# Stick-breaking attention recast as sigmoid products, with its pipeline across the engines reordered, and the token limit for the gathered MoE path

A Trainium2 kernel in raw Bass, reviewed for correctness before it was run.

## The reference

~~~python
import math
import jax, jax.numpy as jnp
from jax import lax
import numpy as np
D_MODEL = 1024
BATCH = 1
SEQ = 256
DEPTH = 2
HEAD_DIM = 128
QBLOCK = 128
A_HEADS = 4
A_KV_RANK = 256
IDX_HEADS = 4
IDX_DIM = 64
DSA_TOPK = 256
B_HEADS = 4
CMP_LEN = 32
CMP_STRIDE = 16
SEL_BLOCK = 64
N_SEL = 8
WINDOW = 512
C_HEADS = 8
NUM_BUCKETS = 32
MAX_DISTANCE = 128
D_FF = 2816
N_EXPERTS = 8
TOP_K = 2
EXPERT_FF = 3584
RMS_EPS = 1e-6
NEG_BIG = -1e30
N_EVEN = (DEPTH + 1) // 2
N_ODD = DEPTH // 2
EVEN_SPLITS = (A_HEADS * HEAD_DIM, A_KV_RANK, IDX_HEADS * IDX_DIM, IDX_DIM, IDX_HEADS,
               B_HEADS * HEAD_DIM, 6 * HEAD_DIM, 3 * B_HEADS)
EVEN_IN = sum(EVEN_SPLITS)
MIX_EVEN = (A_HEADS + B_HEADS) * HEAD_DIM
MIX_ODD = C_HEADS * HEAD_DIM
kernel_name = 'hybrid_dsa_nsa_stickbreak_moe'
def rmsnorm(x, g):
    xf = x.astype(jnp.float32)
    y = xf * lax.rsqrt(jnp.mean(xf * xf, axis=-1, keepdims=True) + RMS_EPS)
    return (y * g.astype(jnp.float32)).astype(x.dtype)
def rel_bucket(dist):
    n = jnp.maximum(dist, 0)
    max_exact = NUM_BUCKETS // 2
    large = max_exact + (jnp.log(jnp.maximum(n, 1).astype(jnp.float32) / max_exact)
                         / math.log(MAX_DISTANCE / max_exact)
                         * (NUM_BUCKETS - max_exact)).astype(jnp.int32)
    large = jnp.minimum(large, NUM_BUCKETS - 1)
    return jnp.where(n < max_exact, n, large)
def masked_softmax(logits, mask):
    lf = jnp.where(mask, logits.astype(jnp.float32), NEG_BIG)
    return jnp.where(mask, jax.nn.softmax(lf, axis=-1), 0.0)
def to_blocks(a, nb):
    return jnp.moveaxis(a.reshape((a.shape[0], nb, QBLOCK) + a.shape[2:]), 1, 0)
def from_blocks(a):
    nb, b, qb = a.shape[:3]
    return jnp.moveaxis(a, 0, 1).reshape((b, nb * qb) + a.shape[3:])
def gather_rows(table, idx):
    return jax.vmap(lambda tb, ii: tb[ii])(table, idx)
def swiglu(h, wg, wu, wd):
    return (jax.nn.silu(h @ wg) * (h @ wu)) @ wd
def even_mixer(h, w_in, kv_norm, w_uk, w_uv, cmp_pos, cmp_w1, cmp_w2, w_out, rel_bias):
    b, s, _ = h.shape
    nb = s // QBLOCK
    offs = [int(o) for o in np.cumsum(EVEN_SPLITS)[:-1]]
    a_q, a_lat, i_q, i_k, i_w, b_q, b_kv, b_g = jnp.split(h @ w_in, offs, axis=-1)
    a_q = a_q.reshape(b, s, A_HEADS, HEAD_DIM)
    c_kv = rmsnorm(a_lat, kv_norm)
    a_k = c_kv @ w_uk
    a_v = c_kv @ w_uv
    i_q = i_q.reshape(b, s, IDX_HEADS, IDX_DIM)
    i_w = i_w * (IDX_HEADS ** -0.5)
    b_q = b_q.reshape(b, s, B_HEADS, HEAD_DIM)
    b_kv = b_kv.reshape(b, s, 6, HEAD_DIM)
    ck_raw, cv_raw, sk, sv, wk, wv = [b_kv[:, :, j] for j in range(6)]
    b_g = jax.nn.sigmoid(b_g.reshape(b, s, 3, B_HEADS))
    n_cmp = (s - CMP_LEN) // CMP_STRIDE + 1
    cmp_start = jnp.arange(n_cmp, dtype=jnp.int32) * CMP_STRIDE
    cmp_tok = cmp_start[:, None] + jnp.arange(CMP_LEN, dtype=jnp.int32)[None, :]
    cmp_end = cmp_start + CMP_LEN - 1
    def compress(kv, j):
        blk = kv[:, cmp_tok] + cmp_pos[j]
        hid = jax.nn.gelu(blk.reshape(b, n_cmp, CMP_LEN * HEAD_DIM) @ cmp_w1[j])
        return hid @ cmp_w2[j]
    ck = compress(ck_raw, 0)
    cv = compress(cv_raw, 1)
    n_sb = s // SEL_BLOCK
    n_sel = min(N_SEL, n_sb)
    sb_start = jnp.arange(n_sb, dtype=jnp.int32) * SEL_BLOCK
    overlap = ((cmp_start[:, None] < sb_start[None, :] + SEL_BLOCK)
               & (cmp_start[:, None] + CMP_LEN > sb_start[None, :])).astype(jnp.float32)
    sk_blocks = sk.reshape(b, n_sb, SEL_BLOCK, HEAD_DIM)
    sv_blocks = sv.reshape(b, n_sb, SEL_BLOCK, HEAD_DIM)
    blk_ids = jnp.arange(n_sb, dtype=jnp.int32)
    sel_off = jnp.arange(SEL_BLOCK, dtype=jnp.int32)
    pad = jnp.zeros((b, WINDOW, HEAD_DIM), wk.dtype)
    wk_pad = jnp.concatenate([pad, wk], axis=1)
    wv_pad = jnp.concatenate([pad, wv], axis=1)
    win_off = jnp.arange(WINDOW + QBLOCK, dtype=jnp.int32)
    k_dsa = min(DSA_TOPK, s // 4)
    key_pos = jnp.arange(s, dtype=jnp.int32)
    bias_a = rel_bias[:, :A_HEADS]
    bias_b = rel_bias[:, A_HEADS:]
    scale = HEAD_DIM ** -0.5
    idx_scale = IDX_DIM ** -0.5
    def block_fn(args):
        qi, qa, iq, iw, qb, g = args
        t = qi * QBLOCK + jnp.arange(QBLOCK, dtype=jnp.int32)
        isc = jax.nn.relu(jnp.einsum('bqhd,bsd->bqhs', iq, i_k) * idx_scale)
        isc = jnp.einsum('bqhs,bqh->bqs', isc, iw).astype(jnp.float32)
        isc = jnp.where(key_pos[None, None, :] <= t[None, :, None], isc, -jnp.inf)
        _, sel_a = lax.top_k(isc, k_dsa)
        ka = gather_rows(a_k, sel_a)
        va = gather_rows(a_v, sel_a)
        la = (jnp.einsum('bqhd,bqkd->bhqk', qa, ka) * scale
              + jnp.moveaxis(bias_a[rel_bucket(t[None, :, None] - sel_a)], -1, 1))
        pa = masked_softmax(la, (sel_a <= t[None, :, None])[:, None])
        oa = jnp.einsum('bhqk,bqkd->bqhd', pa, va)
        lc = (jnp.einsum('bqhd,bnd->bhqn', qb, ck) * scale
              + jnp.moveaxis(bias_b[rel_bucket(t[:, None] - cmp_end[None, :])], -1, 0))
        pc = masked_softmax(lc, (cmp_end[None, :] <= t[:, None])[None, None])
        oc = jnp.einsum('bhqn,bnd->bqhd', pc, cv)
        imp = jnp.einsum('bhqn,nm->bqm', pc, overlap)
        cur = t // SEL_BLOCK
        forced = ((blk_ids[None, :] == 0) | (blk_ids[None, :] == cur[:, None])
                  | (blk_ids[None, :] == cur[:, None] - 1))
        imp = jnp.where(forced[None], jnp.inf,
                        jnp.where(blk_ids[None, None, :] > cur[None, :, None], -jnp.inf, imp))
        _, sel_b = lax.top_k(imp, n_sel)
        ks = gather_rows(sk_blocks, sel_b).reshape(b, QBLOCK, n_sel * SEL_BLOCK, HEAD_DIM)
        vs = gather_rows(sv_blocks, sel_b).reshape(b, QBLOCK, n_sel * SEL_BLOCK, HEAD_DIM)
        tok = (sel_b[..., None] * SEL_BLOCK + sel_off).reshape(b, QBLOCK, n_sel * SEL_BLOCK)
        ls = (jnp.einsum('bqhd,bqkd->bhqk', qb, ks) * scale
              + jnp.moveaxis(bias_b[rel_bucket(t[None, :, None] - tok)], -1, 1))
        ps = masked_softmax(ls, (tok <= t[None, :, None])[:, None])
        osel = jnp.einsum('bhqk,bqkd->bqhd', ps, vs)
        kw = lax.dynamic_slice_in_dim(wk_pad, qi * QBLOCK, WINDOW + QBLOCK, axis=1)
        vw = lax.dynamic_slice_in_dim(wv_pad, qi * QBLOCK, WINDOW + QBLOCK, axis=1)
        wpos = qi * QBLOCK - WINDOW + win_off
        dist = t[:, None] - wpos[None, :]
        lw = (jnp.einsum('bqhd,bkd->bhqk', qb, kw) * scale
              + jnp.moveaxis(bias_b[rel_bucket(dist)], -1, 0))
        pw = masked_softmax(lw, ((wpos[None, :] >= 0) & (dist >= 0) & (dist < WINDOW))[None, None])
        ow = jnp.einsum('bhqk,bkd->bqhd', pw, vw)
        ob = (g[:, :, 0, :, None] * oc + g[:, :, 1, :, None] * osel
              + g[:, :, 2, :, None] * ow)
        o = jnp.concatenate([oa, ob], axis=2).reshape(b, QBLOCK, MIX_EVEN)
        return o.astype(h.dtype)
    xs = (jnp.arange(nb, dtype=jnp.int32), to_blocks(a_q, nb), to_blocks(i_q, nb),
          to_blocks(i_w, nb), to_blocks(b_q, nb), to_blocks(b_g, nb))
    o = from_blocks(lax.map(block_fn, xs))
    return o @ w_out
def odd_mixer(h, w_qkv, w_out):
    b, s, _ = h.shape
    nb = s // QBLOCK
    q, k, v = jnp.split(h @ w_qkv, 3, axis=-1)
    q = q.reshape(b, s, C_HEADS, HEAD_DIM)
    k = k.reshape(b, s, C_HEADS, HEAD_DIM)
    v = v.reshape(b, s, C_HEADS, HEAD_DIM)
    key_pos = jnp.arange(s, dtype=jnp.int32)
    scale = HEAD_DIM ** -0.5
    def block_fn(args):
        qi, qb = args
        t = qi * QBLOCK + jnp.arange(QBLOCK, dtype=jnp.int32)
        z = jnp.einsum('bqhd,bshd->bhqs', qb, k).astype(jnp.float32) * scale
        strict = key_pos[None, :] < t[:, None]
        log_1m = jnp.where(strict, jax.nn.log_sigmoid(-z), 0.0)
        after = lax.cumsum(log_1m, axis=3, reverse=True) - log_1m
        a = jnp.where(strict, jnp.exp(jax.nn.log_sigmoid(z) + after), 0.0)
        o = jnp.einsum('bhqs,bshd->bqhd', a, v)
        return o.reshape(b, QBLOCK, MIX_ODD).astype(h.dtype)
    o = from_blocks(lax.map(block_fn, (jnp.arange(nb, dtype=jnp.int32), to_blocks(q, nb))))
    return o @ w_out
def moe_swiglu(h, w_router, w_gate, w_up, w_down):
    logits = (h @ w_router).astype(jnp.float32)
    top_v, top_i = lax.top_k(logits, TOP_K)
    top_w = jax.nn.softmax(top_v, axis=-1)
    gates = jnp.sum(jax.nn.one_hot(top_i, N_EXPERTS, dtype=jnp.float32) * top_w[..., None], axis=-2)
    gates = gates.astype(h.dtype)
    y = jnp.zeros_like(h)
    for e in range(N_EXPERTS):
        y = y + gates[..., e:e + 1] * swiglu(h, w_gate[e], w_up[e], w_down[e])
    return y
def setup_inputs(seed: int = 0) -> dict:
    key = jax.random.key(seed)
    ks = jax.random.split(key, 32)
    f32 = jnp.float32
    def nrm(k, shape, scale):
        return jax.random.normal(k, shape, f32) * scale
    def gain(k, shape):
        return 1.0 + 0.02 * jax.random.normal(k, shape, f32)
    hd = HEAD_DIM
    return {
        'x': nrm(ks[0], (BATCH, SEQ, D_MODEL), 1.0),
        'rel_bias': nrm(ks[1], (NUM_BUCKETS, A_HEADS + B_HEADS), 0.2),
        'ev_norm_mix': gain(ks[2], (N_EVEN, D_MODEL)),
        'ev_w_in': nrm(ks[3], (N_EVEN, D_MODEL, EVEN_IN), D_MODEL ** -0.5),
        'ev_kv_norm': gain(ks[4], (N_EVEN, A_KV_RANK)),
        'ev_w_uk': nrm(ks[5], (N_EVEN, A_KV_RANK, hd), A_KV_RANK ** -0.5),
        'ev_w_uv': nrm(ks[6], (N_EVEN, A_KV_RANK, hd), A_KV_RANK ** -0.5),
        'ev_cmp_pos': nrm(ks[7], (N_EVEN, 2, CMP_LEN, hd), 0.02),
        'ev_cmp_w1': nrm(ks[8], (N_EVEN, 2, CMP_LEN * hd, hd), (CMP_LEN * hd) ** -0.5),
        'ev_cmp_w2': nrm(ks[9], (N_EVEN, 2, hd, hd), hd ** -0.5),
        'ev_w_out': nrm(ks[10], (N_EVEN, MIX_EVEN, D_MODEL), MIX_EVEN ** -0.5),
        'ev_norm_ffn': gain(ks[11], (N_EVEN, D_MODEL)),
        'ev_w_gate': nrm(ks[12], (N_EVEN, D_MODEL, D_FF), D_MODEL ** -0.5),
        'ev_w_up': nrm(ks[13], (N_EVEN, D_MODEL, D_FF), D_MODEL ** -0.5),
        'ev_w_down': nrm(ks[14], (N_EVEN, D_FF, D_MODEL), D_FF ** -0.5),
        'od_norm_mix': gain(ks[15], (N_ODD, D_MODEL)),
        'od_w_qkv': nrm(ks[16], (N_ODD, D_MODEL, 3 * MIX_ODD), D_MODEL ** -0.5),
        'od_w_out': nrm(ks[17], (N_ODD, MIX_ODD, D_MODEL), MIX_ODD ** -0.5),
        'od_norm_ffn': gain(ks[18], (N_ODD, D_MODEL)),
        'od_w_router': nrm(ks[19], (N_ODD, D_MODEL, N_EXPERTS), D_MODEL ** -0.5),
        'od_w_gate': nrm(ks[20], (N_ODD, N_EXPERTS, D_MODEL, EXPERT_FF), D_MODEL ** -0.5),
        'od_w_up': nrm(ks[21], (N_ODD, N_EXPERTS, D_MODEL, EXPERT_FF), D_MODEL ** -0.5),
        'od_w_down': nrm(ks[22], (N_ODD, N_EXPERTS, EXPERT_FF, D_MODEL), EXPERT_FF ** -0.5),
        'final_norm': gain(ks[23], (D_MODEL,)),
    }
def reference(x, rel_bias, ev_norm_mix, ev_w_in, ev_kv_norm, ev_w_uk, ev_w_uv, ev_cmp_pos,
              ev_cmp_w1, ev_cmp_w2, ev_w_out, ev_norm_ffn, ev_w_gate, ev_w_up, ev_w_down,
              od_norm_mix, od_w_qkv, od_w_out, od_norm_ffn, od_w_router, od_w_gate, od_w_up,
              od_w_down, final_norm):
    for layer in range(DEPTH):
        i = layer // 2
        if layer % 2 == 0:
            x = x + even_mixer(rmsnorm(x, ev_norm_mix[i]), ev_w_in[i], ev_kv_norm[i], ev_w_uk[i],
                               ev_w_uv[i], ev_cmp_pos[i], ev_cmp_w1[i], ev_cmp_w2[i], ev_w_out[i],
                               rel_bias)
            x = x + swiglu(rmsnorm(x, ev_norm_ffn[i]), ev_w_gate[i], ev_w_up[i], ev_w_down[i])
        else:
            x = x + odd_mixer(rmsnorm(x, od_norm_mix[i]), od_w_qkv[i], od_w_out[i])
            x = x + moe_swiglu(rmsnorm(x, od_norm_ffn[i]), od_w_router[i], od_w_gate[i],
                               od_w_up[i], od_w_down[i])
    return rmsnorm(x, final_norm)
_drawn_inputs = setup_inputs
def setup_inputs(seed=0):
    import zlib
    import numpy as np
    out = dict(_drawn_inputs(seed))
    spreads = {}
    factors = {'ev_kv_norm': 8.0,
     'ev_cmp_pos': 4.459,
     'od_norm_ffn': 2.718,
     'final_norm': 8.401,
     'od_norm_mix': 3.641}
    for name, (base, spread) in spreads.items():
        noise = np.random.default_rng([zlib.crc32(name.encode()), seed]).standard_normal(out[name].shape)
        drawn = base * np.exp(spread * noise) if base else spread * noise
        out[name] = __import__('jax').numpy.asarray(drawn.astype(out[name].dtype))
    for name, factor in factors.items():
        out[name] = (out[name] * factor).astype(out[name].dtype)
    return out
~~~

## The kernel before

This version passed the check below.

Parts that the change does not touch are left out, as marked.

~~~python
from contextlib import ExitStack
import numpy as np
import concourse.bass as bass
from concourse import mybir
F32 = mybir.dt.float32
F32R = mybir.dt.float32r
ALU = mybir.AluOpType
ACT = mybir.ActivationFunctionType
AX = mybir.AxisListType
P = 128
SEQ = 256
D = 1024
KD = D // P
T = SEQ // P
HD = 128
AH = BH = 4
CH = 8
RANK = 256
IDX_DIM = 64
NB = 32
MAX_DIST = 128
CMP_LEN, CMP_STRIDE = 32, 16
NCMP = (SEQ - CMP_LEN) // CMP_STRIDE + 1
NCP = NCMP + 1
TOPK = min(256, SEQ // 4)
FF = 2816
EFF = 3584
NE = 8
EPS = 1e-6
NEG = -1e30
UNSEEN = -1e38
TAKEN = -3e38
SCALE = HD ** -0.5
W = 512
O_AQ = 0
O_LAT = O_AQ + AH * HD
O_IQ = O_LAT + RANK
O_IK = O_IQ + 4 * IDX_DIM
O_IW = O_IK + IDX_DIM
O_BQ = O_IW + 4
O_KV = O_BQ + BH * HD
O_BG = O_KV + 6 * HD
UNIT = 2048
R = 6
H = 3
FFN_CHUNKS = [(f, min(W, FF - f)) for f in range(0, FF, W)]
MOE_CHUNKS = [(f, min(W, EFF - f)) for f in range(0, EFF, W)]
# ... lines 48 to 77 left out
def build(nc, x_d, rel_bias, ev_norm_mix, ev_w_in, ev_kv_norm, ev_w_uk, ev_w_uv, ev_cmp_pos, ev_cmp_w1,
# ... lines 79 to 89 left out
    U_CMP = len(units)
# ... lines 91 to 93 left out
    U_WO = [0, 0]
# ... lines 95 to 99 left out
    U_FFN = len(units)
# ... lines 101 to 110 left out
    U_QKV = len(units)
# ... lines 112 to 116 left out
    U_MOE = len(units)
    moe_order = ffn_order(MOE_CHUNKS)
    PER = len(moe_order)
# ... lines 120 to 136 left out
    diag_d = nc.dram_tensor("bias_by_distance", [CH, SEQ + P], F32).ap()
    with ExitStack() as ctx:
        def sb(name, shape, dt=F32):
            return ctx.enter_context(nc.sbuf_tensor(name, shape, dt))
        def sem(name):
            return ctx.enter_context(nc.semaphore(name))
# ... lines 143 to 208 left out
        ps = ctx.enter_context(nc.psum_tensor("ps", [P, 8, W], F32))
# ... lines 210 to 269 left out
        logits_ready = sem("logits_ready")
        exps_done = sem("exps_done")
        probs_ready = sem("probs_ready")
        probT_done = sem("probT_done")
        probT_copied = sem("probT_copied")
        pv_done = sem("pv_done")
        oT_hi_ready = sem("oT_hi_ready")
        oT_ready = sem("oT_ready")
        x_added = sem("x_added")
        silu_done = sem("silu_done")
        h_done = sem("h_done")
        hT_done = sem("hT_done")
        hT_hi_ready = sem("hT_hi_ready")
        hT_ready = sem("hT_ready")
        z_done = sem("z_done")
        log_done = sem("log_done")
        soft_done = sem("soft_done")
        soft_masked = sem("soft_masked")
        stick_arg = sem("stick_arg")
        stick_exp = sem("stick_exp")
        stick_masked = sem("stick_masked")
        wr_hi_ready = sem("wr_hi_ready")
        wr_ready = sem("wr_ready")
        logit_done = sem("logit_done")
        router_max = sem("router_max")
        router_exp = sem("router_exp")
        y_added = sem("y_added")
        iota_ready = sem("iota_ready")
        ones_ready = sem("ones_ready")
        xs_hi_ready = sem("xs_hi_ready")
        xs_lo_ready = sem("xs_lo_ready")
        picks_ready = sem("picks_ready")
        places_done = sem("places_done")
        count_ready = sem("count_ready")
        place_ready = sem("place_ready")
# ... lines 305 to 324 left out
        BATCH = [("dsa", 0), ("dsa", 1), ("sel", 0), ("win", 0), ("cmp", 0), ("sel", 1), ("win", 1), ("cmp", 1)]
        GROUP = [0, 1, 2, 2, 2, 3, 3, 3]
        NBATCH = len(BATCH)
        def keys(b):
            kind, t = BATCH[b]
            return P * (t + 1) if kind != "cmp" else (NCMP - CMP_STRIDE // 2 if t == 0 else NCMP)
        def key_bias(b):
            kind, t = BATCH[b]
            heads = slice(0, AH) if kind == "dsa" else slice(AH, AH + BH)
            if kind == "cmp":
                first = P * (1 - t) + CMP_LEN - 1
                return bias_kT[:, heads, first:first + CMP_STRIDE * (keys(b) - 1) + 1:CMP_STRIDE]
            return bias_kT[:, heads, P * (1 - t):P * (1 - t) + keys(b)]
        def logit_tile(b, n):
            return work[:, b % 2, :].rearrange("p (h s) -> p h s", h=4)[:, :, 0:n]
        def prob_tile(b, n):
            return work[:, 2 + b % 2, :].rearrange("p (h s) -> p h s", h=4)[:, :, 0:n]
        def score_psum(first, n):
            return ps[:, first:first + 2, :].rearrange("p a (h s) -> p (a h) s", s=SEQ)[:, :, 0:n]
        STICK = [(1, 0), (1, 1), (0, 0), (0, 1)]
        NSTICK = len(STICK)
        def unit(ring, n):
            a, b = shape_of(n)
            return ring[:, n % (R if ring is raw else H), 0:a * b]
        def unit3(ring, n):
            a, b = shape_of(n)
            return unit(ring, n).rearrange("p (a b) -> p a b", a=a)
        GB = bounds(MOE_CHUNKS)
        NC = len(MOE_CHUNKS)
        def few(eng):
            eng.wait_ge(count_ready, 1)
            return eng.value_load(most_i[0:1, 0:1], min_val=0, max_val=SEQ) <= 8
        @block.sync
        def _(sp):
            for n, (pieces, a, b) in enumerate(units):
                if n >= R:
                    sp.wait_ge(lo_ready, n - R + 1)
                for src, d, cnt in pieces:
                    sp.dma_start(unit3(raw, n)[:, :, d:d + cnt], src).then_inc(raw_landed[n % R], 16)
            with sp.Fori(0, NE) as e:
                for i, (kind, c, q) in enumerate(moe_order):
                    n = U_MOE + i
                    sp.wait_ge(lo_ready, at(n - R + 1, e, PER))
                    if kind == "down":
                        src = moe_down[bass.ds(e, 1), c, :, 2 * q:2 * q + 2, :].rearrange("e p j n -> (e p) j n")
                    else:
                        view = moe_gate if kind == "gate" else moe_up
# ... lines 372 to 378 left out
        def row_to_all(row):
            return bass.AP(tensor=row.tensor, offset=row.offset, ap=[[0, P], [1, row.shape[0]]])
        @block.gpsimd
        def _(pool):
            pool.memset(ident[:], 0.0).then_inc(ident_ready, 1)
            pool.memset(flip[:], 0.0).then_inc(flip_ready, 1)
            pool.wait_ge(ident_ready, 1)
            pool.affine_select(out=ident[:], in_=ident[:], compare_op=ALU.not_equal, fill=1.0, base=0,
                               pattern=[[-1, P]], channel_multiplier=1).then_inc(ident_ready, 1)
            pool.wait_ge(flip_ready, 1)
            pool.affine_select(out=flip[:], in_=flip[:], compare_op=ALU.not_equal, fill=1.0, base=-(P - 1),
                               pattern=[[1, P]], channel_multiplier=1).then_inc(flip_ready, 1)
            pool.iota(iota[:], [[1, P]], base=0, channel_multiplier=0, allow_small_or_imprecise_dtypes=True)\
                .then_inc(iota_ready, 1)
            pool.memset(before[:], 1.0).then_inc(iota_ready, 1)
            pool.wait_ge(iota_ready, 2)
            pool.affine_select(out=before[:], in_=before[:], compare_op=ALU.is_gt, fill=0.0, base=0,
                               pattern=[[1, P]], channel_multiplier=-1).then_inc(iota_ready, 1)
            pool.wait_ge(diag_copied, 1)
            pool.dma_start(diag_d, diag_sb[:]).then_inc(diag_stored, 16)
# ... lines 399 to 401 left out
            pool.wait_ge(bias_copied, 4)
            pool.affine_select(out=bias_kT[:], in_=bias_kT[:], compare_op=ALU.is_ge, fill=NEG, base=P,
                               pattern=[[0, 8], [-1, SEQ]], channel_multiplier=1).then_inc(bias_masked, 1)
            pool.wait_ge(gates_ready, 1)
            pool.affine_select(out=gates[:, 0, 0:BH], in_=gates[:, 0, 0:BH], compare_op=ALU.is_ge, fill=0.0,
                               base=-(CMP_LEN - 1), pattern=[[0, BH]], channel_multiplier=1)\
                .then_inc(gates_masked, 1)
            for i, t in enumerate((1, 0)):
                pool.wait_ge(idx_summed, i + 1)
                n = P * (t + 1)
                pool.affine_select(out=iscore[:, t, 0:n], in_=iscore[:, t, 0:n], compare_op=ALU.is_ge, fill=UNSEEN,
                                   base=P * t, pattern=[[-1, n]], channel_multiplier=1).then_inc(idx_masked, 1)
            pool.wait_ge(xs_ready, 2)
            pool.dma_start(gain[:, 0, :], row_to_all(gains[2])).then_inc(gain_loaded[2], 16)
            pool.wait_ge(xs_ready, 4)
            pool.dma_start(gain[:, 1, :], row_to_all(gains[3])).then_inc(gain_loaded[3], 16)
            pool.wait_ge(xs_ready, 6)
            pool.dma_start(gain[:, 0, :], row_to_all(gains[4])).then_inc(gain_loaded[4], 16)
            for b in range(NSTICK + 1):
                if b < NSTICK:
                    t, _ = STICK[b]
                    n = P * (t + 1)
                    pool.wait_ge(soft_done, b + 1)
                    lt = logit_tile(b, n)
                    pool.affine_select(out=lt, in_=lt, compare_op=ALU.is_gt, fill=0.0, base=P * t,
                                       pattern=[[0, 4], [-1, n]], channel_multiplier=1).then_inc(soft_masked, 1)
                if b:
                    t, _ = STICK[b - 1]
                    n = P * (t + 1)
                    pool.wait_ge(stick_exp, b)
                    pt = prob_tile(b - 1, n)
                    pool.affine_select(out=pt, in_=pt, compare_op=ALU.is_gt, fill=0.0, base=P * t,
                                       pattern=[[0, 4], [-1, n]], channel_multiplier=1).then_inc(stick_masked, 1)
        @block.scalar
        def _(act):
            chain = [0]
            def link(ins):
                chain[0] += 1
                ins.then_inc(act_chain, 1)
                act.wait_ge(act_chain, chain[0])
            act.dma_start(x[:], x_d[0].rearrange("(t p) d -> p t d", p=P)).then_inc(x_loaded, 16)
            act.dma_start(gain[:, 0, :], row_to_all(gains[0])).then_inc(gain_loaded[0], 16)
            act.dma_start(rel_sb[:], rel_bias).then_inc(buckets_loaded, 16)
            act.dma_start(bucket_sb[:], buckets_d).then_inc(buckets_loaded, 16)
            act.dma_start(pos_sb[:], ev_cmp_pos[0].rearrange("j l d -> l j d")).then_inc(small_loaded, 16)
            act.dma_start(wuk[:], ev_w_uk[0].rearrange("(p k) d -> p k d", k=2)).then_inc(small_loaded, 16)
            act.dma_start(wuv[:], ev_w_uv[0].rearrange("(p k) d -> p k d", k=2)).then_inc(small_loaded, 16)
            act.dma_start(w2[:], ev_cmp_w2[0].rearrange("j p d -> p j d")).then_inc(small_loaded, 16)
# ... lines 450 to 462 left out
            def norm_std(count, col=0):
                act.activation(root[:], root[:], ACT.Sqrt)
                act.wait_ge(var_ready, count)
                act.activation(stat[:, col + 2:col + 4], stat[:, col:col + 2], ACT.Sqrt).then_inc(std_ready, 1)
# ... lines 467 to 482 left out
            projected(0, 2)
            act.activation(iqT, score_psum(0, SEQ)[:, 0:2, :], ACT.Copy).then_inc(proj_copied, 1)
            act.activation(ikT, ps[:, 1, 0:SEQ], ACT.Copy).then_inc(proj_copied, 1)
            projected(1, 4)
            act.activation(qT[:, 0:4, :], score_psum(2, SEQ), ACT.Copy).then_inc(proj_copied, 1)
            for a in range(4):
                act.wait_ge(bias_flipped, a + 1)
# ... lines 490 to 503 left out
            projected(3, 8)
            act.activation(qT[:, 4:8, :], score_psum(2, SEQ), ACT.Copy).then_inc(proj_copied, 1)
            act.wait_ge(latT_done, 1)
            act.activation(latT[:], ps[:, 4, :].rearrange("p (k s) -> p k s", k=2), ACT.Copy)\
                .then_inc(latT_copied, 1)
            projected(4, 10)
            act.activation(rawT, score_psum(0, SEQ)[:, 0:2, :], ACT.Copy).then_inc(proj_copied, 1)
            act.activation(kv[:, 4 * SEQ:6 * SEQ].rearrange("p (b s) -> p b s", b=2),
                           score_psum(0, SEQ)[:, 2:4, :], ACT.Copy).then_inc(proj_copied, 1)
            act.wait_ge(akv_done, 1)
            act.activation(akT, ps[:, 5, 0:SEQ], ACT.Copy).then_inc(akv_copied, 1)
# ... lines 515 to 520 left out
            act.wait_ge(gelu_arg, 1)
            act.activation(hid3[:], hid2[:], ACT.Exp, scale=-2.0 * (2.0 / np.pi) ** 0.5).then_inc(gelu_exp, 1)
            act.wait_ge(ckv_done, 1)
            act.activation(ckT[:, 0:NCMP], ps[:, 4, 0:NCMP], ACT.Copy).then_inc(ckv_copied, 1)
            act.activation(cv[0:NCMP, :], ps[0:NCMP, 5, 0:HD], ACT.Copy).then_inc(ckv_copied, 1)
            splits_to(U_WO[0] + H)
            def exps(b):
# ... lines 528 to 532 left out
                ins.then_inc(exps_done, 1)
            def copy_probT(b, n, bank):
                act.wait_ge(probT_done, b + 1)
                if n < P:
                    act.activation(probT[0:n, 0], ps[0:n, bank, :].rearrange("p (h q) -> p h q", h=4),
                                   ACT.Copy).then_inc(probT_copied, 1)
                else:
                    act.activation(probT[:, 0:n // P], ps[:, bank:bank + n // P, :].rearrange("p t (h q) -> p t h q", h=4),
                                   ACT.Copy).then_inc(probT_copied, 1)
            def heads_hi(g, heads, t, bank):
                act.activation(xT_hi[:, heads, P * t:P * t + P], ps[:, bank, :].rearrange("p (h q) -> p h q", h=4),
                               ACT.Copy).then_inc(oT_hi_ready, 1)
            exps(0)
            exps(1)
            for b in range(NBATCH):
                copy_probT(b, keys(b), 4)
                g = GROUP[b]
                if b + 1 == NBATCH or GROUP[b + 1] != g:
                    act.wait_ge(pv_done, b + 1)
                    heads_hi(g, slice(4 * (g // 2), 4 * (g // 2) + 4), g % 2, 6 + g % 2)
                if b + 2 < NBATCH:
# ... lines 554 to 580 left out
                            act.wait_ge(h_done, at(i - T + 1, e, per_c))
                        act.activation(work[:, 0, W * t:W * t + w], ps[:, 4 + (4 * c + t) % 3, 0:w], ACT.Silu)\
                            .then_inc(silu_done, 1)
                    if c:
                        hT_high(c - 1, 1)
                    to(d_end + 2)
                    hT_high(c, 0)
                hT_high(len(chunks) - 1, 1)
                to(total)
            norm_std(3)
            xT_high(1)
            ffn(FFN_CHUNKS, U_FFN)
            splits_to(U_QKV + H)
            norm_std(4)
            xT_high(2)
            for g in range(6):
                splits_to(U_QKV + 2 * g + 4)
                act.wait_ge(units_used, U_QKV + 2 * g + 2)
                if g < 2:
                    act.activation(qT[:, 4 * g:4 * g + 4, :], score_psum(2 * g, SEQ), ACT.Copy, scale=SCALE)\
                        .then_inc(proj_copied, 1)
                elif g < 4:
                    act.activation(bias_kT[:, 4 * g - 8:4 * g - 4, :], score_psum(2 * g, SEQ), ACT.Copy)\
                        .then_inc(proj_copied, 1)
                else:
                    act.activation(v1[:, :, W * (g - 4):W * (g - 4) + W], ps[:, 2 * g - 8:2 * g - 6, :], ACT.Copy)\
                        .then_inc(proj_copied, 1)
            splits_to(U_WO[1] + H)
            def stick_logs(b):
                n = P * (STICK[b][0] + 1)
                act.wait_ge(z_done, b + 1)
                if b >= 2:
                    act.wait_ge(stick_arg, b - 1)
                zt, lt = score_psum(4 + 2 * (b % 2), n), logit_tile(b, n)
                link(act.activation(lt, zt, ACT.Abs))
                link(act.activation(lt, lt, ACT.Exp, scale=-1.0))
                act.activation(lt, lt, ACT.Ln, bias=1.0).then_inc(log_done, 1)
            def stick_exps(b):
                n = P * (STICK[b][0] + 1)
                act.wait_ge(stick_arg, b + 1)
                act.activation(prob_tile(b, n), prob_tile(b, n), ACT.Exp).then_inc(stick_exp, 1)
            for b in range(NSTICK + 1):
                if b < NSTICK:
                    stick_logs(b)
                if b:
                    t, g = STICK[b - 1]
                    stick_exps(b - 1)
                    copy_probT(NBATCH + b - 1, P * (t + 1), 0)
                    act.wait_ge(pv_done, NBATCH + b)
                    heads_hi(4 + b - 1, slice(4 * g, 4 * g + 4), t, 2 + (b - 1) % 2)
            splits_to(U_MOE)
            norm_std(5)
            act.activation(wr_hi[:], wr[:], ACT.Copy).then_inc(wr_hi_ready, 1)
            xT_high(3)
            act.activation(xs_hi[:], work[:, 0:T, :], ACT.Copy).then_inc(xs_hi_ready, 1)
            for t in range(T):
                act.wait_ge(router_max, t + 1)
                act.activation(rexp[:, t], rlog[:, t, 0:NE], ACT.Exp, bias=rneg[:, t:t + 1]).then_inc(router_exp, 1)
            def gathered_high(e=None):
                for b in range(2):
                    act.wait_ge(gathered, at(b + 1 if e is None else b + 3, e, 2))
                    act.activation(xg_hi[:, 4 * b:4 * b + 4, :], ps[:, 2 + b, :].rearrange("p (k s) -> p k s", k=4),
                                   ACT.Copy).then_inc(xg_hi_ready, 1)
            def y_high(e=None):
                act.wait_ge(units_used, at(U_MOE if e is not None else U_MOE + NE * PER, e, PER))
# ... lines 646 to 679 left out
        def _(dve):
# ... lines 681 to 710 left out
            def xT_low(i):
                for b in range(4):
                    dve.wait_ge(xT_hi_ready, 4 * i + b + 1)
                    dst = xT_lo[:, 2 * b:2 * b + 2, :]
                    dve.tensor_tensor(dst, ps[:, b, :].rearrange("p (k s) -> p k s", k=2),
                                      xT_hi[:, 2 * b:2 * b + 2, :].bitcast(F32), ALU.subtract).then_inc(xT_ready, 1)
            dve.memset(root[:], 1.0)
            dve.memset(ones[:], 1.0).then_inc(ones_ready, 1)
            dve.wait_ge(x_loaded, 16)
            norm(0, 1)
# ... lines 721 to 724 left out
            link(dve.tensor_copy(small[:], ps[:, 1, SEQ:SEQ + 32].rearrange("p (t n) -> p t n", t=T)))
            dve.tensor_scalar(small[:, :, 0:4], small[:, :, 0:4], 0.5, None, ALU.mult).then_inc(small_copied, 1)
            splits_to(8)
            dve.wait_ge(proj_copied, 4)
            dve.wait_ge(xT_done, 4)
            for t in range(T):
                link(dve.tensor_tensor_reduce(work[:, 1, RANK * t:RANK * t + RANK], tok[:, t, 0:RANK],
                                              tok[:, t, 0:RANK], 1.0, 0.0, ALU.mult, ALU.add, stat[:, 4 + t:5 + t]))
            dve.tensor_scalar(stat[:, 4:6], stat[:, 4:6], 1.0 / RANK, EPS, ALU.mult, ALU.add).then_inc(var_ready, 1)
            def index_sum(i, t):
                n = P * (t + 1)
# ... lines 736 to 759 left out
            for t in range(T):
                dve.scalar_tensor_tensor(out=tok[:, t, 0:RANK], in0=tok[:, t, 0:RANK], scalar=stat[:, 6 + t:7 + t],
                                         in1=kv_gain[:], op0=ALU.mult, op1=ALU.mult).then_inc(lat_ready, 1)
            splits_to(10)
            dve.wait_ge(bias_flipped, 4)
# ... lines 765 to 780 left out
            for j in range(2):
                dve.wait_ge(blk_hi_ready, j + 1)
                dve.tensor_tensor(blk_lo[:, j], work[:, 1, W * j:W * j + W].rearrange("p (l n) -> p l n", n=NCP),
                                  blk_hi[:, j].bitcast(F32), ALU.subtract).then_inc(blk_ready, 1)
            splits_to(U_WO[0])
            dve.wait_ge(units_used, U_WO[0])
            link(dve.tensor_copy(hid[:], ps[:, 7, 64:64 + 2 * NCP].rearrange("p (j n) -> p j n", j=2)))
            link(dve.tensor_tensor(hid2[:], hid[:], hid[:], ALU.mult))
            link(dve.tensor_scalar(hid2[:], hid2[:], 0.044715, 1.0, ALU.mult, ALU.add))
            dve.tensor_tensor(hid2[:], hid2[:], hid[:], ALU.mult).then_inc(gelu_arg, 1)
            dve.wait_ge(gelu_exp, 1)
            link(dve.tensor_scalar(hid3[:], hid3[:], 1.0, None, ALU.add))
            link(dve.reciprocal(hid3[:], hid3[:]))
            dve.tensor_tensor(hid[:], hid[:], hid3[:], ALU.mult).then_inc(hid_ready, 1)
            splits_to(U_WO[0] + H)
            def logits(b):
# ... lines 797 to 802 left out
                if kind == "dsa":
                    out_of = iscore[:, t, 0:n].unsqueeze(1).broadcast_to([P, 4, n])
                    link(dve.scalar_tensor_tensor(out=lt, in0=out_of, scalar=NEG, in1=lt, op0=ALU.mult, op1=ALU.add))
                dve.tensor_reduce(negmax[:, b % 2, :], lt, AX.X, ALU.max, negate=True).then_inc(logits_ready, 1)
            def normalise(b):
                kind, t = BATCH[b]
# ... lines 809 to 816 left out
                dve.tensor_tensor(pt, pt, iv.unsqueeze(2).broadcast_to([P, 4, n]), ALU.mult)\
                    .then_inc(probs_ready, 1)
            def heads_lo(i, heads, t, bank):
                dve.wait_ge(oT_hi_ready, i + 1)
                dve.tensor_tensor(xT_lo[:, heads, P * t:P * t + P], ps[:, bank, :].rearrange("p (h q) -> p h q", h=4),
                                  xT_hi[:, heads, P * t:P * t + P].bitcast(F32), ALU.subtract).then_inc(oT_ready, 1)
            dve.wait_ge(bias_masked, 1)
            dve.wait_ge(gates_masked, 1)
# ... lines 825 to 846 left out
            def ffn(chunks, first, e=None, cbase=0):
# ... lines 848 to 865 left out
                for c, (g_end, u_end, d_end) in enumerate(ends):
# ... lines 867 to 872 left out
                    for t in range(T):
# ... lines 874 to 877 left out
                        dve.tensor_tensor(work[:, 1, W * t:W * t + w], work[:, 0, W * t:W * t + w],
                                          ps[:, 4 + (4 * c + 2 + t) % 3, 0:w], ALU.mult).then_inc(h_done, 1)
                    to(d_end + 2)
                    hT_low(c, 0)
# ... lines 882 to 886 left out
                for t in range(T):
                    for n in range(2):
                        xs = x[:, t, W * n:W * n + W]
                        if e is None:
                            ins = dve.tensor_tensor(xs, xs, ps[:, 2 * t + n, :], ALU.add)
                        else:
                            ins = dve.scalar_tensor_tensor(out=xs, in0=ps[:, 2 * t + n, :],
                                                           scalar=rgate[:, t, bass.ds(e, 1)], in1=xs,
                                                           op0=ALU.mult, op1=ALU.add)
                ins.then_inc(y_added, 1)
            ffn(FFN_CHUNKS, U_FFN)
            dve.wait_ge(y_added, 1)
            splits_to(U_QKV + H - 1)
            norm(2, 4)
            xT_low(2)
            splits_to(U_WO[1] + H)
            def softplus(b):
                t, g = STICK[b]
                n = P * (t + 1)
                dve.wait_ge(log_done, b + 1)
                lt, zt = logit_tile(b, n), score_psum(4 + 2 * (b % 2), n)
                dve.scalar_tensor_tensor(out=lt, in0=zt, scalar=0.0, in1=lt, op0=ALU.max, op1=ALU.add)\
                    .then_inc(soft_done, 1)
            def stick(b):
                t, g = STICK[b]
                n = P * (t + 1)
                dve.wait_ge(soft_masked, b + 1)
                if b >= 2:
                    dve.wait_ge(probT_done, NBATCH + b - 1)
                lt, pt, zt = logit_tile(b, n), prob_tile(b, n), score_psum(4 + 2 * (b % 2), n)
                for h in range(4):
                    ins = dve.tensor_tensor_scan(pt[:, h, ::-1], ones[:, 0:n], lt[:, h, ::-1], 0.0,
                                                 ALU.mult, ALU.add)
                link(ins)
                dve.tensor_tensor(pt, zt, pt, ALU.subtract).then_inc(stick_arg, 1)
            for b in range(NSTICK):
                softplus(b)
                stick(b)
                if b:
                    t, g = STICK[b - 1]
                    heads_lo(4 + b - 1, slice(4 * g, 4 * g + 4), t, 2 + (b - 1) % 2)
            t, g = STICK[-1]
            heads_lo(4 + NSTICK - 1, slice(4 * g, 4 * g + 4), t, 2 + (NSTICK - 1) % 2)
            add_out(1)
            norm(3, 5)
            dve.wait_ge(wr_hi_ready, 1)
            dve.tensor_tensor(wr_lo[:], wr[:], wr_hi[:].bitcast(F32), ALU.subtract).then_inc(wr_ready, 1)
            xT_low(3)
            dve.wait_ge(xs_hi_ready, 1)
            dve.tensor_tensor(xs_lo[:], work[:, 0:T, :], xs_hi[:].bitcast(F32), ALU.subtract).then_inc(xs_lo_ready, 1)
            link(dve.memset(rlog[:], TAKEN))
            link(dve.memset(rtop[:], TAKEN))
            link(dve.memset(rgate[:], 0.0))
            link(dve.memset(rpick[:], 0.0))
            dve.wait_ge(logit_done, 1)
            for t in range(T):
                link(dve.tensor_copy(rlog[:, t, 0:NE], ps[:, 4, NE * t:NE * t + NE]))
                link(dve.max(top8[:], rlog[:, t]))
                link(dve.tensor_copy(rtop[:, t, 0:2], top8[:, 0:2]))
                dve.tensor_scalar(rneg[:, t:t + 1], top8[:, 0:1], -1.0, None, ALU.mult).then_inc(router_max, 1)
                link(dve.match_replace(rsel[:, t], rtop[:, t], rlog[:, t], UNSEEN))
                link(dve.tensor_tensor(rpick[:, t, 0:NE], rsel[:, t, 0:NE], rlog[:, t, 0:NE], ALU.not_equal))
                dve.wait_ge(router_exp, t + 1)
                gt = rgate[:, t, 0:NE]
                link(dve.tensor_tensor(gt, rexp[:, t], rpick[:, t, 0:NE], ALU.mult))
                link(dve.tensor_reduce(rsum[:, t:t + 1], gt, AX.X, ALU.add))
                link(dve.reciprocal(rsum[:, t:t + 1], rsum[:, t:t + 1]))
                dve.tensor_scalar(gt, gt, rsum[:, t:t + 1], None, ALU.mult).then_inc(picks_ready, 1)
            dve.wait_ge(places_done, 1)
            link(dve.memset(rplace[:], 0.0))
            link(dve.tensor_copy(rplace[:, :, 0:NE], ps[:, 4, 16:32].rearrange("p (t e) -> p t e", t=T)))
            link(dve.tensor_copy(rcount[:], ps[:, 4, 32:40]))
            link(dve.tensor_reduce(most[:], rcount[0:1, :], AX.X, ALU.max))
            dve.tensor_copy(most_i[:], most[:]).then_inc(count_ready, 1)
            def make_place(e=None):
                col = slice(0, 1) if e is None else bass.ds(e + 1, 1)
# ... lines 963 to 966 left out
            def gathered_low(e=None):
                for b in range(2):
                    dve.wait_ge(xg_hi_ready, at(b + 1 if e is None else b + 3, e, 2))
                    dst = slice(4 * b, 4 * b + 4)
                    dve.tensor_tensor(xg_lo[:, dst, :], ps[:, 2 + b, :].rearrange("p (k s) -> p k s", k=4),
                                      xg_hi[:, dst, :].bitcast(F32), ALU.subtract).then_inc(xg_ready, 1)
            def y_low(e=None):
                dve.wait_ge(y_hi_ready, at(1 if e is not None else NE + 1, e, 1))
                dve.tensor_tensor(y_lo, ps[:, 0:2, :].rearrange("p a n -> p (a n)"), y_hi.bitcast(F32), ALU.subtract)\
                    .then_inc(y_ready, 1)
            def add_scattered(i, e=None):
# ... lines 978 to 984 left out
                dve.scalar_tensor_tensor(out=xs, in0=ps[:, 2 + i % 2, :], scalar=gate_col[:, i // 2:i // 2 + 1],
                                         in1=xs, op0=ALU.mult, op1=ALU.add).then_inc(scatter_added, 1)
            fits = few(dve)
            dve.wait_ge(iota_ready, 3)
            link(dve.memset(placeT[:].bitcast(F32), 0.0))
            dve.memset(gate_col[:], 0.0).then_inc(gate_ready, 1)
            with dve.If(fits):
                make_place()
                gathered_low()
                with dve.Fori(0, NE) as e:
# ... lines 995 to 1001 left out
                    for c, (g_end, u_end, d_end) in enumerate(GB):
# ... lines 1003 to 1021 left out
                        dve.tensor_tensor(hT_lo[:, :, 0:P], ps[:, 7, :].rearrange("p (j q) -> p j q", q=P),
                                          hT_hi[:, :, 0:P].bitcast(F32), ALU.subtract).then_inc(g_hT_ready, 1)
                    to(PER)
                    gathered_low(e)
# ... lines 1026 to 1035 left out
        def _(pe):
# ... lines 1037 to 1172 left out
            for b in range(NBATCH):
# ... lines 1174 to 1183 left out
                for c in range(max(n // P, 1)):
# ... lines 1185 to 1187 left out
                    ins = pe.matmul(ps[:, 6 + g % 2, :], val, probT[0:m, c].rearrange("p h q -> p (h q)"),
                                    start=(first and c == 0), stop=(b + 1 == NBATCH or GROUP[b + 1] != g),
                                    skip_group_check=True)
                ins.then_inc(pv_done, 1)
            def project_out(layer):
                pe.wait_ge(oT_ready, 4 * layer + 4)
# ... lines 1194 to 1197 left out
            def ffn(chunks, first, e=None, cbase=0):
# ... lines 1199 to 1201 left out
                def bank_free(c, i):
# ... lines 1203 to 1206 left out
                    pe.wait_ge(silu_done if pi < 2 else h_done, at(T * (cbase + pc) + pi % 2 + 1, e, per_c))
                def gate_or_up(c, base, i0, start_n):
                    w = chunks[c][1]
                    nk = UNIT // w
# ... lines 1211 to 1234 left out
                def down(c, start_n):
                    w = chunks[c][1]
                    pe.wait_ge(hT_ready, at(T * (cbase + c) + T, e, per_c))
                    for q in range(cu[c][1]):
# ... lines 1239 to 1241 left out
                        for jj in range(2):
                            j = 2 * q + jj
                            for t in range(T):
                                ts = slice(P * t, P * t + P)
                                for m in range(2):
                                    cols = slice(W * m, W * m + W)
                                    ins = three(ps[:, 2 * t + m, :], hT_hi[:, j, ts], hT_lo[:, j, ts],
                                                wh[:, jj, cols], wl[:, jj, cols], c == 0 and j == 0,
# ... lines 1250 to 1261 left out
                transpose_h(len(chunks) - 1, 1)
                down(len(chunks) - 1, ends[-1][2])
            ffn(FFN_CHUNKS, U_FFN)
            transpose_x(2)
            for g in range(4):
                project_T(U_QKV + 2 * g, 4, 2 * g)
            pe.wait_ge(proj_copied, 9)
            project(U_QKV + 8, (0, 1))
            project(U_QKV + 10, (2, 3))
            def stick_scores(b):
                t, g = STICK[b]
                n = P * (t + 1)
                if b == 0:
                    pe.wait_ge(proj_copied, 11)
                if b >= 2:
                    pe.wait_ge(stick_arg, b - 1)
                out = score_psum(4 + 2 * (b % 2), n)
                for h in range(4):
                    hd = 4 * g + h
                    ins = pe.matmul(out[:, h, :], qT[:, hd, P * t:P * t + P], bias_kT[:, hd, 0:n], start=True, stop=True)
                ins.then_inc(z_done, 1)
            stick_scores(0)
            for b in range(NSTICK):
                t, g = STICK[b]
                n = P * (t + 1)
                if b + 1 < NSTICK:
                    stick_scores(b + 1)
                if b == 0:
                    pe.wait_ge(proj_copied, 13)
                pe.wait_ge(stick_masked, b + 1)
                for c in range(n // P):
                    for h in range(4):
                        ins = pe.transpose(ps[:, c, P * h:P * h + P], prob_tile(b, n)[:, h, P * c:P * c + P], ident[:])
                ins.then_inc(probT_done, 1)
                if b >= 2:
                    pe.wait_ge(oT_ready, 4 + b - 1)
                pe.wait_ge(probT_copied, NBATCH + b + 1)
                for h in range(4):
                    hd = 4 * g + h
                    for c in range(n // P):
                        ins = pe.matmul(ps[:, 2 + b % 2, P * h:P * h + P], v1[:, c, HD * hd:HD * hd + HD],
                                        probT[:, c, h, :], start=(h == 0 and c == 0), stop=(h == 3),
                                        skip_group_check=True)
                ins.then_inc(pv_done, 1)
            project_out(1)
            transpose_x(3)
            pe.wait_ge(wr_ready, 1)
            for t in range(T):
                ts = slice(P * t, P * t + P)
                for k in range(KD):
                    ins = three(ps[:, 4, NE * t:NE * t + NE], xT_hi[:, k, ts], xT_lo[:, k, ts], wr_hi[:, k, :],
# ... lines 1313 to 1318 left out
            pe.matmul(ps[:, 4, 24:32], before[:], pk[1], start=True, stop=False)
            pe.matmul(ps[:, 4, 24:32], ones[:, 0:P], pk[0], start=False, stop=True)
            pe.matmul(ps[:, 4, 32:40], ones[:, 0:P], pk[0], start=True, stop=False)
            pe.matmul(ps[:, 4, 32:40], ones[:, 0:P], pk[1], start=False, stop=True).then_inc(places_done, 1)
            def gather(e=None):
                pe.wait_ge(place_ready, at(1 if e is None else 2, e, 1))
# ... lines 1325 to 1348 left out
            with pe.If(fits):
                gather()
                with pe.Fori(0, NE) as e:
                    def columns(c, base, which):
                        gi = 2 * c + which
                        if gi >= 3:
                            pc, pw = (gi - 3) // 2, (gi - 3) % 2
                            pe.wait_ge(g_h_done if pw else g_silu_done, at(pc + 1, e, NC))
                        for q in range(2):
# ... lines 1358 to 1364 left out
                            ins.then_inc(units_used, 1)
                    def rows(c, base):
                        pe.wait_ge(g_hT_ready, at(c + 1, e, NC))
                        for q in range(2):
# ... lines 1369 to 1403 left out
_INS = ['x', 'rel_bias', 'ev_norm_mix', 'ev_w_in', 'ev_kv_norm', 'ev_w_uk', 'ev_w_uv', 'ev_cmp_pos', 'ev_cmp_w1',
        'ev_cmp_w2', 'ev_w_out', 'ev_norm_ffn', 'ev_w_gate', 'ev_w_up', 'ev_w_down', 'od_norm_mix', 'od_w_qkv',
        'od_w_out', 'od_norm_ffn', 'od_w_router', 'od_w_gate', 'od_w_up', 'od_w_down', 'final_norm']
def kernel(**inputs):
# ... lines 1408 to 1413 left out
    for name in _INS:
        a = _np.ascontiguousarray(inputs[name])
        arrays[f"in_{name}_dram"] = a
        args.append(nc.dram_tensor(f"in_{name}_dram", a.shape, _mybir.dt.from_np(a.dtype), kind="ExternalInput").ap())
    out = nc.dram_tensor("out_0_dram", (1, SEQ, D), _mybir.dt.from_np(_np.dtype("float32")), kind="ExternalOutput").ap()
# ... lines 1419 to 1422 left out
~~~

## The change

The odd layer's stick-breaking weights are now computed directly as `sigmoid(z)` times the exclusive reverse product of `sigmoid(-z)`, in place of a softplus, a running sum and an exponential. ScalarE makes both sigmoids from one activation table, and the second overwrites the scores in PSUM. VectorE forms the product with a multiplying scan, and GpSimd masks only the diagonal 128-key block. Scores are issued two batches ahead so the engines overlap, and experts with up to 128 tokens each take the gathered MoE path.

~~~diff
--- before.py
+++ after.py
@@ -281,13 +281,12 @@
         hT_done = sem("hT_done")
         hT_hi_ready = sem("hT_hi_ready")
         hT_ready = sem("hT_ready")
         z_done = sem("z_done")
-        log_done = sem("log_done")
-        soft_done = sem("soft_done")
-        soft_masked = sem("soft_masked")
-        stick_arg = sem("stick_arg")
-        stick_exp = sem("stick_exp")
+        rest_ready = sem("rest_ready")
+        beta_ready = sem("beta_ready")
+        rest_masked = sem("rest_masked")
+        sticks_done = sem("sticks_done")
         stick_masked = sem("stick_masked")
         wr_hi_ready = sem("wr_hi_ready")
         wr_ready = sem("wr_ready")
         logit_done = sem("logit_done")
@@ -352,9 +351,9 @@
         GB = bounds(MOE_CHUNKS)
         NC = len(MOE_CHUNKS)
         def few(eng):
             eng.wait_ge(count_ready, 1)
-            return eng.value_load(most_i[0:1, 0:1], min_val=0, max_val=SEQ) <= 8
+            return eng.value_load(most_i[0:1, 0:1], min_val=0, max_val=SEQ) <= P
         @block.sync
         def _(sp):
             for n, (pieces, a, b) in enumerate(units):
                 if n >= R:
@@ -418,21 +417,19 @@
             pool.wait_ge(xs_ready, 6)
             pool.dma_start(gain[:, 0, :], row_to_all(gains[4])).then_inc(gain_loaded[4], 16)
             for b in range(NSTICK + 1):
                 if b < NSTICK:
-                    t, _ = STICK[b]
-                    n = P * (t + 1)
-                    pool.wait_ge(soft_done, b + 1)
-                    lt = logit_tile(b, n)
-                    pool.affine_select(out=lt, in_=lt, compare_op=ALU.is_gt, fill=0.0, base=P * t,
-                                       pattern=[[0, 4], [-1, n]], channel_multiplier=1).then_inc(soft_masked, 1)
+                    n = P * (STICK[b][0] + 1)
+                    pool.wait_ge(rest_ready, b + 1)
+                    lt = logit_tile(b, n)[:, :, n - P:n]
+                    pool.affine_select(out=lt, in_=lt, compare_op=ALU.is_gt, fill=1.0, base=0,
+                                       pattern=[[0, 4], [-1, P]], channel_multiplier=1).then_inc(rest_masked, 1)
                 if b:
-                    t, _ = STICK[b - 1]
-                    n = P * (t + 1)
-                    pool.wait_ge(stick_exp, b)
-                    pt = prob_tile(b - 1, n)
-                    pool.affine_select(out=pt, in_=pt, compare_op=ALU.is_gt, fill=0.0, base=P * t,
-                                       pattern=[[0, 4], [-1, n]], channel_multiplier=1).then_inc(stick_masked, 1)
+                    n = P * (STICK[b - 1][0] + 1)
+                    pool.wait_ge(sticks_done, b)
+                    pt = prob_tile(b - 1, n)[:, :, n - P:n]
+                    pool.affine_select(out=pt, in_=pt, compare_op=ALU.is_gt, fill=0.0, base=0,
+                                       pattern=[[0, 4], [-1, P]], channel_multiplier=1).then_inc(stick_masked, 1)
         @block.scalar
         def _(act):
             chain = [0]
             def link(ins):
@@ -592,8 +589,9 @@
             ffn(FFN_CHUNKS, U_FFN)
             splits_to(U_QKV + H)
             norm_std(4)
             xT_high(2)
+            act.activation(root[:], root[:], ACT.Sigmoid)
             for g in range(6):
                 splits_to(U_QKV + 2 * g + 4)
                 act.wait_ge(units_used, U_QKV + 2 * g + 2)
                 if g < 2:
@@ -605,30 +603,25 @@
                 else:
                     act.activation(v1[:, :, W * (g - 4):W * (g - 4) + W], ps[:, 2 * g - 8:2 * g - 6, :], ACT.Copy)\
                         .then_inc(proj_copied, 1)
             splits_to(U_WO[1] + H)
-            def stick_logs(b):
+            def sigmoids(b):
                 n = P * (STICK[b][0] + 1)
                 act.wait_ge(z_done, b + 1)
                 if b >= 2:
-                    act.wait_ge(stick_arg, b - 1)
-                zt, lt = score_psum(4 + 2 * (b % 2), n), logit_tile(b, n)
-                link(act.activation(lt, zt, ACT.Abs))
-                link(act.activation(lt, lt, ACT.Exp, scale=-1.0))
-                act.activation(lt, lt, ACT.Ln, bias=1.0).then_inc(log_done, 1)
-            def stick_exps(b):
-                n = P * (STICK[b][0] + 1)
-                act.wait_ge(stick_arg, b + 1)
-                act.activation(prob_tile(b, n), prob_tile(b, n), ACT.Exp).then_inc(stick_exp, 1)
-            for b in range(NSTICK + 1):
-                if b < NSTICK:
-                    stick_logs(b)
-                if b:
-                    t, g = STICK[b - 1]
-                    stick_exps(b - 1)
-                    copy_probT(NBATCH + b - 1, P * (t + 1), 0)
-                    act.wait_ge(pv_done, NBATCH + b)
-                    heads_hi(4 + b - 1, slice(4 * g, 4 * g + 4), t, 2 + (b - 1) % 2)
+                    act.wait_ge(sticks_done, b - 1)
+                zt = score_psum(4 + 2 * (b % 2), n)
+                act.activation(logit_tile(b, n), zt, ACT.Sigmoid, scale=-1.0).then_inc(rest_ready, 1)
+                act.activation(zt, zt, ACT.Sigmoid).then_inc(beta_ready, 1)
+            sigmoids(0)
+            sigmoids(1)
+            for b in range(NSTICK):
+                t, g = STICK[b]
+                copy_probT(NBATCH + b, P * (t + 1), 0)
+                if b + 2 < NSTICK:
+                    sigmoids(b + 2)
+                act.wait_ge(pv_done, NBATCH + b + 1)
+                heads_hi(4 + b, slice(4 * g, 4 * g + 4), t, 2 + b % 2)
             splits_to(U_MOE)
             norm_std(5)
             act.activation(wr_hi[:], wr[:], ACT.Copy).then_inc(wr_hi_ready, 1)
             xT_high(3)
@@ -899,35 +892,28 @@
             splits_to(U_QKV + H - 1)
             norm(2, 4)
             xT_low(2)
             splits_to(U_WO[1] + H)
-            def softplus(b):
+            def sticks(b):
                 t, g = STICK[b]
                 n = P * (t + 1)
-                dve.wait_ge(log_done, b + 1)
-                lt, zt = logit_tile(b, n), score_psum(4 + 2 * (b % 2), n)
-                dve.scalar_tensor_tensor(out=lt, in0=zt, scalar=0.0, in1=lt, op0=ALU.max, op1=ALU.add)\
-                    .then_inc(soft_done, 1)
-            def stick(b):
-                t, g = STICK[b]
-                n = P * (t + 1)
-                dve.wait_ge(soft_masked, b + 1)
                 if b >= 2:
                     dve.wait_ge(probT_done, NBATCH + b - 1)
-                lt, pt, zt = logit_tile(b, n), prob_tile(b, n), score_psum(4 + 2 * (b % 2), n)
+                lt, pt, beta = logit_tile(b, n), prob_tile(b, n), score_psum(4 + 2 * (b % 2), n)
+                dve.memset(pt[:, :, n - 1:n], 1.0)
+                dve.wait_ge(rest_masked, b + 1)
                 for h in range(4):
-                    ins = dve.tensor_tensor_scan(pt[:, h, ::-1], ones[:, 0:n], lt[:, h, ::-1], 0.0,
-                                                 ALU.mult, ALU.add)
+                    ins = dve.tensor_tensor_scan(pt[:, h, 0:n - 1][:, ::-1], lt[:, h, 1:n][:, ::-1],
+                                                 ones[:, 0:n - 1], 1.0, ALU.mult, ALU.mult)
                 link(ins)
-                dve.tensor_tensor(pt, zt, pt, ALU.subtract).then_inc(stick_arg, 1)
+                dve.wait_ge(beta_ready, b + 1)
+                dve.tensor_tensor(pt, beta, pt, ALU.mult).then_inc(sticks_done, 1)
+            sticks(0)
             for b in range(NSTICK):
-                softplus(b)
-                stick(b)
-                if b:
-                    t, g = STICK[b - 1]
-                    heads_lo(4 + b - 1, slice(4 * g, 4 * g + 4), t, 2 + (b - 1) % 2)
-            t, g = STICK[-1]
-            heads_lo(4 + NSTICK - 1, slice(4 * g, 4 * g + 4), t, 2 + (NSTICK - 1) % 2)
+                if b + 1 < NSTICK:
+                    sticks(b + 1)
+                t, g = STICK[b]
+                heads_lo(4 + b, slice(4 * g, 4 * g + 4), t, 2 + b % 2)
             add_out(1)
             norm(3, 5)
             dve.wait_ge(wr_hi_ready, 1)
             dve.tensor_tensor(wr_lo[:], wr[:], wr_hi[:].bitcast(F32), ALU.subtract).then_inc(wr_ready, 1)
@@ -1273,27 +1259,28 @@
                 n = P * (t + 1)
                 if b == 0:
                     pe.wait_ge(proj_copied, 11)
                 if b >= 2:
-                    pe.wait_ge(stick_arg, b - 1)
+                    pe.wait_ge(sticks_done, b - 1)
                 out = score_psum(4 + 2 * (b % 2), n)
                 for h in range(4):
                     hd = 4 * g + h
                     ins = pe.matmul(out[:, h, :], qT[:, hd, P * t:P * t + P], bias_kT[:, hd, 0:n], start=True, stop=True)
                 ins.then_inc(z_done, 1)
             stick_scores(0)
+            stick_scores(1)
             for b in range(NSTICK):
                 t, g = STICK[b]
                 n = P * (t + 1)
-                if b + 1 < NSTICK:
-                    stick_scores(b + 1)
                 if b == 0:
                     pe.wait_ge(proj_copied, 13)
                 pe.wait_ge(stick_masked, b + 1)
                 for c in range(n // P):
                     for h in range(4):
                         ins = pe.transpose(ps[:, c, P * h:P * h + P], prob_tile(b, n)[:, h, P * c:P * c + P], ident[:])
                 ins.then_inc(probT_done, 1)
+                if b + 2 < NSTICK:
+                    stick_scores(b + 2)
                 if b >= 2:
                     pe.wait_ge(oT_ready, 4 + b - 1)
                 pe.wait_ge(probT_copied, NBATCH + b + 1)
                 for h in range(4):
~~~

## The check

The check is the build for the chip, then a run in the instruction-level simulator with its race detector on. The run must end, and the outputs must be finite and agree with the reference within bounds. The ways it can end:

A. it passes
B. a data race: two accesses to the same memory (SBUF, PSUM or DRAM) that nothing orders, a PSUM bank conflict among them
C. a semaphore race: a wait that different increments can meet, or an increment or clear that is not ordered with a wait and can change what the wait sees
D. deadlock or hang: instructions wait on each other for ever, whether the build finds the cycle, the simulator stops, or the run times out
E. NaN or inf turns up in an output or on the way
F. wrong values: finite, but they differ from the reference by more than the check allows
G. a read of memory that was never written or still holds another tile's data, or an access out of bounds
H. the build refuses the kernel: no space, an operand or instruction that the hardware rules do not allow, or a check of the builder such as low-precision accumulation
I. the chip stops the program with an error

## The review, before the run

**Algebra.** The scan writes `pt[:, h, 0:n - 1]` backwards from `lt[:, h, 1:n]` with initial 1.0 and two multiplies. So `pt[n-2] = lt[n-1]`, and in general `pt[j]` is the product of `lt[k]` for k > j. Column n-1 comes from the memset to 1.0. That is the exclusive reverse product the reference exponentiates. As in the old scan, data0 meets the state first.

**Masks.** For the last block the condition is p - s > 0, which is strict causality for both values of t. With t = 1, keys 0..127 are all earlier than the queries, so skipping them is right. Fill 1.0 is neutral for the product, and fill 0.0 clears the weights.

**Score banks 4/5 and 6/7.**
- PE writes, ACT reads and overwrites, DVE reads.
- `z_done` orders PE before ACT, and `beta_ready` orders ACT before DVE.
- `pe.wait_ge(sticks_done, b - 1)` orders DVE before batch b's scores.
- `stick_scores(1)` still follows `proj_copied` 11 and precedes the wait for 13, as before.

**ACT in-place write.** The first sigmoid reads `zt` and the next ACT instruction overwrites it with no link. This is write-after-read on one engine, with no wait between the two. It is the one ordering between two ACT instructions here that rests on engine order alone.

**`logit_tile`.** ACT writes it, Pool masks it and DVE scans it, through `rest_ready` and `rest_masked`. Reuse at b+2 waits for `sticks_done`, which follows the linked scans.

**`prob_tile`.** The memset for b ≥ 2 follows `probT_done >= NBATCH + b - 1`, the transposes of b-2. The memset and the first three scans carry no increment, but the linked fourth scan completes after them; the old code relied on the same. Pool masks after `sticks_done`, and PE reads after `stick_masked`.

**Deadlock trace.**
- Pool's order is lt0, lt1, pt0, lt2, pt1, lt3, pt2, pt3.
- pt1 sits behind lt2, which needs the third sigmoid pair. That needs `copy_probT` of batch 0 and `z_done` 3.
- PE issues score 2 right after batch 0's transposes and before waiting for `probT_copied`, so nothing circles back.
- lt3 needs score 3, issued after batch 1's transposes, which need pt1.
- DVE reaches `heads_lo` for batch 0 after `sticks(1)`. PE needs it only at b = 2 (`oT_ready` 5), and b = 3 needs 6.

**Counts.** `rest_ready`, `beta_ready`, `rest_masked`, `sticks_done` and `stick_masked` each reach 4, and no wait exceeds 4. `pv_done` and `probT_done` run on to `NBATCH + 4` as before.

**Banks 0 to 3.** Transposes reuse banks 0/1 after `probT_copied`. PV alternates banks 2 and 3 behind `oT_ready`. No two engines meet in a bank.

**Hardware rules.** ACT writes fp32 to PSUM, which the Trainium skill's PSUM page allows. The DVE multiply has one PSUM input. The reversed views extend an access form already in use.

**Numerics.** `od_norm_mix` is scaled by 3.641, so z has a standard deviation near 13. Products underflow to zero where the reference's exponential does too. Rounding over 255 factors stays near 1.5e-5 relative. An overflow inside a sigmoid would give 0, not NaN. `root` becomes 0.73 and then 0.855, still a harmless positive dummy.

**Gathered MoE.** `few` now compares with P = 128. Expected load is 64 tokens per expert, so the gathered branch very likely runs, where the limit of 8 forced the other branch. The visible parts hold:
- `rplace` and `rpick` are zeroed for the lookahead column e+1 = 8.
- `placeT` and `gate_col` start at zero, so the first deferred scatter adds nothing.
- Banks 0/1, which `y_high` reads first, hold finite old data.
- 128 slots match `iota` and `before`.

Much of this branch is not shown, and the previous pass does not vouch for it. It deserves the least trust, ahead of the in-place PSUM sigmoid.

Chances: A 81%, B 6%, C 1%, D 3%, E 1%, F 4%, G 2%, H 2%, I 0%.

Forecast: A.

## The result

The version passed the check.

## Why

The check passed as a whole. The readings below come from the printed lines, and no run with a part removed is shown.

**Score banks, overwritten in place.** PE writes banks 4/5 and 6/7, ACT reads them and then writes `sigmoid(z)` over them, and DVE reads that.
- `z_done`, `beta_ready` and `pe.wait_ge(sticks_done, b - 1)` order PE, ACT, DVE and the next use by PE.
- The two activations are ordered only by ACT's own program order, and the race detector reported nothing on this pair. Had the `scale=-1.0` call come second, it would have been a read-after-write with no link, and even when ordered it would have read `sigmoid(z)` in place of z and given finite wrong weights (not run).
- PE's wait is not the only guard. `stick_scores(b)` is issued after PE has waited on `stick_masked` for batch b-2, and Pool raises that only after `sticks_done` has counted the same batch. A wait on `rest_ready` in its place would therefore not have exposed `beta` of batch b-2 (not run).

**Scores two ahead.** `stick_scores(1)` comes straight after `stick_scores(0)`, as it already did in the first trip of the old loop; what moved is `stick_scores(b + 2)`, now issued between batch b's transposes and its PV. The wait `proj_copied` 11 inside the first one covers both pairs of banks and every `bias_kT` copy. Wait 13 still comes before the first PV.

**No cycle.**
- Pool's order is lt0, lt1, pt0, lt2, pt1, lt3, pt2, pt3. lt2 needs the third scores, which PE issues after batch 0's transposes. Those need pt0, and pt0 comes before lt2 in Pool's order.
- Had Pool taken lt2 ahead of pt0, Pool would have waited for PE and PE for Pool (not run).

**Scan and masks.**
- `pt[:, h, 0:n - 1]` takes its factors from `lt[:, h, 1:n]`, so the product leaves out its own key. An unshifted slice would have multiplied in `sigmoid(-z)` of the key itself.
- `fill=1.0` is neutral in a product. The old 0.0, right for a sum of logs, would have zeroed weights of allowed keys.
- `base=0` matches the sliced block. With `base=P * t` kept, the t = 1 block would not have been masked at all. None of these three was run.
- Column n-1 is s' = 127 in the last block, and p - 127 > 0 holds for no query. Pool therefore zeroes it, so the memset to 1.0 does not decide any result.

**`prob_tile` reuse.** For b ≥ 2, `probT_done` protects it. For b = 0 and 1 the memset now runs before `rest_masked`, with no wait of its own in `sticks`. It is still ordered. DVE's `heads_lo` of the even layer waits on `oT_hi_ready`, which ACT raises after `pv_done`, and PE raises that after the last even transposes. `project_out(0)` needs all four `oT_ready` increments before the FFN can begin.

**What stays open.** 256 tokens with two picks each over 8 experts put at least 64 on the fullest expert. The limit of 8 therefore always sent the earlier version to the other branch. With a limit of 128 the data decide, and no run prints which branch was taken. The pass shows that whichever branch ran was right for the checked input. Much of the gathered code is left out above.

## On a chip

The Trainium skill's "ScalarE: Activation LUTs" page gives sigmoid a generation budget of 40 ULP, so up to 255 multiplied factors could drift by about 1e-3 relative if every error reached that budget with the same sign; nothing shown says whether the simulator reproduces the table's error. The in-place second sigmoid rests on ScalarE's program order alone, and no chip run of that pattern is shown.

## The review in hindsight

The forecast was right. What decided it was tracing each new wait to its producer: the order lt0, lt1, pt0, lt2 on Pool against PE's placement of `stick_scores(b + 2)`, and `sticks_done` as the guard on both the score banks and `logit_tile`.

Two steps were thinner than they looked. "The memset for b ≥ 2 follows `probT_done >= NBATCH + b - 1`" leaves out b = 0 and 1, where the change moved the first write of `prob_tile` ahead of the section's waits. The order there comes from the even layer's `heads_lo` chain, which the review never cited.

"Rounding over 255 factors stays near 1.5e-5 relative" counts only the multiplications and not the error of the sigmoid table. Neither gap changed the result in the simulator.

Calling the gathered MoE branch the least trusted place was sound, since the earlier pass could not have exercised it. The result does not confirm that the branch ran.

## What to carry to other kernels

When a sum of logs becomes a product, recheck the neutral fill of every mask, the initial value of the scan and the shift that makes it exclusive. When work is issued further ahead, list each engine's order and find for every wait the producer that comes before it, including the first trips, which often have no reuse wait. When a threshold selects between branches, work out which branch the earlier passing version could reach, because its pass says nothing about the values or the ordering of the other when it runs.
